# Opening phase of the block kernel: DMA issue queues, issue-order edges, memory key/value weight prefetch, and step layout of the input normalisation

A Trainium2 kernel in Tile, reviewed for correctness before it was run.

## The reference

~~~python
import math
import jax, jax.numpy as jnp
from jax import lax
import numpy as np
D_MODEL = 1024
BATCH = 1
SEQ = 1024
DEPTH = 1
MEM_LEN = 256
EPS = 1e-6
CHUNK = 64
SSD_D_INNER = D_MODEL
SSD_HEAD_DIM = 64
SSD_HEADS = SSD_D_INNER // SSD_HEAD_DIM
SSD_GROUPS = 2
SSD_STATE = 128
SSD_CONV = 4
SSD_CONV_CH = SSD_D_INNER + 2 * SSD_GROUPS * SSD_STATE
DT_MIN = 1e-3
DT_MAX = 1e-1
GLA_HEADS = 4
GLA_DK = D_MODEL // 2
GLA_DV = D_MODEL
GLA_HEAD_K = GLA_DK // GLA_HEADS
GLA_HEAD_V = GLA_DV // GLA_HEADS
GLA_GATE_RANK = 16
GLA_TAU = 16.0
XATTN_HEADS = 4
XATTN_HEAD_DIM = D_MODEL // XATTN_HEADS
D_FF = -((-8 * D_MODEL) // (3 * 256)) * 256
IN_SIZES = (SSD_D_INNER, SSD_CONV_CH, SSD_HEADS,
            GLA_DK, GLA_DK, GLA_DV, GLA_DV, GLA_GATE_RANK,
            D_MODEL, D_MODEL)
IN_WIDTH = sum(IN_SIZES)
kernel_name = "hybrid_ssd_gla_gated_merge_block"
def rmsnorm(x, g):
    xf = x.astype(jnp.float32)
    y = xf * lax.rsqrt(jnp.mean(xf * xf, axis=-1, keepdims=True) + EPS)
    return (y * g.astype(jnp.float32)).astype(x.dtype)
def causal_dwconv(x, w, b):
    y = lax.conv_general_dilated(x, w, window_strides=(1,), padding=[(SSD_CONV - 1, 0)],
                                 dimension_numbers=('NWC', 'WIO', 'NWC'),
                                 feature_group_count=x.shape[-1])
    return y + b
def segsum_exp(a):
    L = a.shape[-1]
    cs = jnp.cumsum(a, axis=-1)
    mask = jnp.tril(jnp.ones((L, L), dtype=bool))
    diff = cs[..., :, None] - cs[..., None, :]
    return jnp.where(mask, jnp.exp(jnp.where(mask, diff, 0.0)), 0.0)
def ssd_mixer(z, xBC, dt_raw, conv_w, conv_b, dt_bias, A_log, D_skip, norm_g):
    Bsz, S, _ = z.shape
    nc = S // CHUNK
    G, R, P, N = SSD_GROUPS, SSD_HEADS // SSD_GROUPS, SSD_HEAD_DIM, SSD_STATE
    xBC = jax.nn.silu(causal_dwconv(xBC, conv_w, conv_b)).astype(jnp.float32)
    xs, Bm, Cm = jnp.split(xBC, [SSD_D_INNER, SSD_D_INNER + G * N], axis=-1)
    dt = jax.nn.softplus(dt_raw.astype(jnp.float32) + dt_bias.astype(jnp.float32))
    A = -jnp.exp(A_log.astype(jnp.float32))
    x_heads = xs.reshape(Bsz, S, SSD_HEADS, P)
    X = (x_heads * dt[..., None]).reshape(Bsz, nc, CHUNK, G, R, P)
    a = (dt * A).reshape(Bsz, nc, CHUNK, G, R).transpose(0, 3, 4, 1, 2)
    Bc = Bm.reshape(Bsz, nc, CHUNK, G, N)
    Cc = Cm.reshape(Bsz, nc, CHUNK, G, N)
    a_cs = jnp.cumsum(a, axis=-1)
    Lmat = segsum_exp(a)
    CB = jnp.einsum('bclgn,bcsgn->bcgls', Cc, Bc)
    y_diag = jnp.einsum('bcgls,bgrcls,bcsgrp->bclgrp', CB, Lmat, X)
    decay_states = jnp.exp(a_cs[..., -1:] - a_cs)
    states = jnp.einsum('bclgn,bgrcl,bclgrp->bcgrpn', Bc, decay_states, X)
    chunk_decay = jnp.exp(a_cs[..., -1])
    def chunk_step(state, inp):
        st_c, dec_c = inp
        return state * dec_c[..., None, None] + st_c, state
    init = jnp.zeros((Bsz, G, R, P, N), jnp.float32)
    _, prev = lax.scan(chunk_step, init, (jnp.moveaxis(states, 1, 0), jnp.moveaxis(chunk_decay, 3, 0)))
    prev = jnp.moveaxis(prev, 0, 1)
    y_off = jnp.einsum('bclgn,bcgrpn,bgrcl->bclgrp', Cc, prev, jnp.exp(a_cs))
    y = (y_diag + y_off).reshape(Bsz, S, SSD_HEADS, P) + D_skip.astype(jnp.float32)[:, None] * x_heads
    y = y.reshape(Bsz, S, SSD_D_INNER) * jax.nn.silu(z.astype(jnp.float32))
    y = rmsnorm(y.reshape(Bsz, S, G, SSD_D_INNER // G), norm_g.reshape(G, SSD_D_INNER // G))
    return y.reshape(Bsz, S, SSD_D_INNER).astype(z.dtype)
def gla_mixer(q, k, v, r, a1, w_a2, b_a, norm_g):
    Bsz, S, _ = q.shape
    nc = S // CHUNK
    H, dk, dv = GLA_HEADS, GLA_HEAD_K, GLA_HEAD_V
    log_alpha = jax.nn.log_sigmoid((a1 @ w_a2 + b_a).astype(jnp.float32)) / GLA_TAU
    qc = q.astype(jnp.float32).reshape(Bsz, nc, CHUNK, H, dk) * (dk ** -0.5)
    kc = k.astype(jnp.float32).reshape(Bsz, nc, CHUNK, H, dk)
    vc = v.astype(jnp.float32).reshape(Bsz, nc, CHUNK, H, dv)
    bcum = jnp.cumsum(log_alpha.reshape(Bsz, nc, CHUNK, H, dk), axis=2)
    b_last = bcum[:, :, -1:]
    q_t = qc * jnp.exp(bcum)
    k_t = kc * jnp.exp(-bcum)
    k_h = kc * jnp.exp(b_last - bcum)
    mask = jnp.tril(jnp.ones((CHUNK, CHUNK), dtype=bool))
    att = jnp.where(mask, jnp.einsum('bclhd,bcshd->bchls', q_t, k_t), 0.0)
    o_intra = jnp.einsum('bchls,bcshv->bclhv', att, vc)
    U = jnp.einsum('bclhd,bclhv->bchdv', k_h, vc)
    dec = jnp.exp(b_last[:, :, 0])
    def chunk_step(state, inp):
        u_c, d_c = inp
        return state * d_c[..., None] + u_c, state
    init = jnp.zeros((Bsz, H, dk, dv), jnp.float32)
    _, prev = lax.scan(chunk_step, init, (jnp.moveaxis(U, 1, 0), jnp.moveaxis(dec, 1, 0)))
    prev = jnp.moveaxis(prev, 0, 1)
    o_inter = jnp.einsum('bclhd,bchdv->bclhv', q_t, prev)
    o = (o_intra + o_inter).reshape(Bsz, S, H, dv)
    o = rmsnorm(o, norm_g).reshape(Bsz, S, GLA_DV)
    return (o * jax.nn.silu(r.astype(jnp.float32))).astype(q.dtype)
def hybrid_mixer(n, w_in, conv_w, conv_b, dt_bias, A_log, D_skip, ssd_norm,
                 gla_w_a2, gla_b_a, gla_norm, w_up_ssd, w_up_gla, w_o):
    proj = n @ w_in
    idx = np.cumsum(IN_SIZES)[:-1].tolist()
    z, xBC, dt_raw, q, k, v, r, a1, g_ssd, g_gla = jnp.split(proj, idx, axis=-1)
    y_ssd = ssd_mixer(z, xBC, dt_raw, conv_w, conv_b, dt_bias, A_log, D_skip, ssd_norm)
    y_gla = gla_mixer(q, k, v, r, a1, gla_w_a2, gla_b_a, gla_norm)
    merged = jax.nn.sigmoid(g_ssd) * (y_ssd @ w_up_ssd) + jax.nn.sigmoid(g_gla) * (y_gla @ w_up_gla)
    return merged @ w_o
def mem_cross_attention(n, m, w_xq, w_xkv, w_xo):
    Bsz, S, _ = n.shape
    q = (n @ w_xq).reshape(Bsz, S, XATTN_HEADS, XATTN_HEAD_DIM)
    k, v = jnp.split(m @ w_xkv, 2, axis=-1)
    k = k.reshape(Bsz, -1, XATTN_HEADS, XATTN_HEAD_DIM)
    v = v.reshape(Bsz, -1, XATTN_HEADS, XATTN_HEAD_DIM)
    s = jnp.einsum('bshd,bmhd->bhsm', q, k).astype(jnp.float32) * (XATTN_HEAD_DIM ** -0.5)
    p = jax.nn.softmax(s, axis=-1).astype(v.dtype)
    o = jnp.einsum('bhsm,bmhd->bshd', p, v).reshape(Bsz, S, D_MODEL)
    return o @ w_xo
def swiglu(n, w_ffn_in, w_ffn_out):
    g, u = jnp.split(n @ w_ffn_in, 2, axis=-1)
    return (jax.nn.silu(g) * u) @ w_ffn_out
def setup_inputs(seed: int = 0) -> dict:
    key = jax.random.key(seed)
    ks = jax.random.split(key, 26)
    f32 = jnp.float32
    L = DEPTH
    def nrm(k, shape, scale):
        return jax.random.normal(k, shape, f32) * scale
    def gain(k, shape):
        return 1.0 + 0.02 * jax.random.normal(k, shape, f32)
    dt = jnp.exp(jax.random.uniform(ks[6], (L, SSD_HEADS), f32, math.log(DT_MIN), math.log(DT_MAX)))
    dt_bias = dt + jnp.log(-jnp.expm1(-dt))
    A_log = jnp.log(jax.random.uniform(ks[7], (L, SSD_HEADS), f32, 1.0, 16.0))
    return {
        "x": jax.random.normal(ks[0], (BATCH, SEQ, D_MODEL), f32),
        "mem": jax.random.normal(ks[1], (BATCH, MEM_LEN, D_MODEL), f32),
        "norm_mix": gain(ks[2], (L, D_MODEL)),
        "w_in": nrm(ks[3], (L, D_MODEL, IN_WIDTH), D_MODEL ** -0.5),
        "ssd_conv_w": nrm(ks[4], (L, SSD_CONV, 1, SSD_CONV_CH), SSD_CONV ** -0.5),
        "ssd_conv_b": nrm(ks[5], (L, SSD_CONV_CH), 0.02),
        "ssd_dt_bias": dt_bias,
        "ssd_A_log": A_log,
        "ssd_D": 1.0 + 0.1 * jax.random.normal(ks[8], (L, SSD_HEADS), f32),
        "ssd_norm": gain(ks[9], (L, SSD_D_INNER)),
        "gla_w_a2": nrm(ks[10], (L, GLA_GATE_RANK, GLA_DK), GLA_GATE_RANK ** -0.5),
        "gla_b_a": nrm(ks[11], (L, GLA_DK), 0.02),
        "gla_norm": gain(ks[12], (L, GLA_HEAD_V)),
        "w_up_ssd": nrm(ks[13], (L, SSD_D_INNER, D_MODEL), SSD_D_INNER ** -0.5),
        "w_up_gla": nrm(ks[14], (L, GLA_DV, D_MODEL), GLA_DV ** -0.5),
        "w_o": nrm(ks[15], (L, D_MODEL, D_MODEL), D_MODEL ** -0.5),
        "norm_xattn": gain(ks[16], (L, D_MODEL)),
        "norm_mem": gain(ks[17], (L, D_MODEL)),
        "w_xq": nrm(ks[18], (L, D_MODEL, D_MODEL), D_MODEL ** -0.5),
        "w_xkv": nrm(ks[19], (L, D_MODEL, 2 * D_MODEL), D_MODEL ** -0.5),
        "w_xo": nrm(ks[20], (L, D_MODEL, D_MODEL), D_MODEL ** -0.5),
        "norm_ffn": gain(ks[21], (L, D_MODEL)),
        "w_ffn_in": nrm(ks[22], (L, D_MODEL, 2 * D_FF), D_MODEL ** -0.5),
        "w_ffn_out": nrm(ks[23], (L, D_FF, D_MODEL), D_FF ** -0.5),
        "norm_final": gain(ks[24], (D_MODEL,)),
    }
def reference(x, mem, norm_mix, w_in, ssd_conv_w, ssd_conv_b, ssd_dt_bias, ssd_A_log, ssd_D, ssd_norm,
              gla_w_a2, gla_b_a, gla_norm, w_up_ssd, w_up_gla, w_o, norm_xattn, norm_mem, w_xq, w_xkv,
              w_xo, norm_ffn, w_ffn_in, w_ffn_out, norm_final):
    h = x
    for i in range(DEPTH):
        h = h + hybrid_mixer(rmsnorm(h, norm_mix[i]), w_in[i], ssd_conv_w[i], ssd_conv_b[i], ssd_dt_bias[i],
                             ssd_A_log[i], ssd_D[i], ssd_norm[i], gla_w_a2[i], gla_b_a[i], gla_norm[i],
                             w_up_ssd[i], w_up_gla[i], w_o[i])
        h = h + mem_cross_attention(rmsnorm(h, norm_xattn[i]), rmsnorm(mem, norm_mem[i]),
                                    w_xq[i], w_xkv[i], w_xo[i])
        h = h + swiglu(rmsnorm(h, norm_ffn[i]), w_ffn_in[i], w_ffn_out[i])
    return rmsnorm(h, norm_final)
_drawn_inputs = setup_inputs
def setup_inputs(seed=0):
    import zlib
    import numpy as np
    out = dict(_drawn_inputs(seed))
    spreads = {}
    factors = {'norm_mix': 2.714,
     'ssd_conv_b': 3.782,
     'ssd_norm': 5.675,
     'gla_b_a': 8.0,
     'gla_norm': 8.0,
     'norm_xattn': 8.0,
     'norm_mem': 8.0,
     'norm_ffn': 11.496,
     'norm_final': 8.116,
     'ssd_D': 8.0}
    for name, (base, spread) in spreads.items():
        noise = np.random.default_rng([zlib.crc32(name.encode()), seed]).standard_normal(out[name].shape)
        drawn = base * np.exp(spread * noise) if base else spread * noise
        out[name] = __import__('jax').numpy.asarray(drawn.astype(out[name].dtype))
    for name, factor in factors.items():
        out[name] = (out[name] * factor).astype(out[name].dtype)
    return out
~~~

## The kernel before

This version passed the check below.

Parts that the change does not touch are left out, as marked.

~~~python
import math
from contextlib import ExitStack
import concourse.bass as bass
import concourse.tile as tile
from concourse import mybir
from concourse._compat import with_exitstack
from concourse.masks import make_identity
F32 = mybir.dt.float32
F32R = mybir.dt.float32r
I32 = mybir.dt.int32
AF = mybir.ActivationFunctionType
ALU = mybir.AluOpType
AX = mybir.AxisListType
P = 128
TOK = 1024
D = 1024
NB = D // P
HALF = TOK // 2
MEM = 256
EPS = 1e-6
Z0, XBC0, DT0, Q0, K0, V0, R0, A0, GS0, GG0 = 0, 1024, 2560, 2576, 3088, 3600, 4624, 5648, 5664, 6688
D_FF = 2816
KP = D_FF // 256
CH = 128
NCH = TOK // CH
NH = 16
GH = 8
TAU = 16.0
XSC = 256 ** -0.5
QSC = 128 ** -0.5
PRIO = 1000
AHEAD = 200
CHAIN = ("B11", "B21", "T1", "B22", "T2", "T3", "T4")
SPACED = ("B11", "T1", "T2", "B21", "T3", "B22", "T4")
LATE = ("B11", "T1", "T2", "B22", "T3", "B21", "T4")
class Tensor:
    def __init__(s, e, now):
        s.e, s.now = e, now
    def matmul(s, o, x, y, **kw):
        s.now[0] += math.prod(y.shape[1:]) / 2400 * (1 if y.dtype == F32R else 4)
        return s.e.matmul(o, x, y, **kw)
    def transpose(s, o, x, i):
        s.now[0] += x.shape[0] / 600
        return s.e.transpose(o, x, i)
class Meter:
    def __init__(s, e, now, fixed, each):
        s.e, s.now, s.fixed, s.each, s.t = e, now, fixed, each, 0.0
    def after(s, ap):
        return max(s.t, s.now[0]) + s.fixed + s.each * math.prod(ap.shape[1:])
    def __getattr__(s, name):
        f = getattr(s.e, name)
# ... lines 52 to 56 left out
def block_kernel(ctx: ExitStack, tc: tile.TileContext, t: dict, out: bass.AP):
    nc = tc.nc
    now = [0.0]
    PE, ACT, SP = Tensor(nc.tensor, now), nc.scalar, nc.sync
    DVE, POOL = Meter(nc.vector, now, 0.06, 1.04e-3), Meter(nc.gpsimd, now, 0.08, 2.25e-3)
    shared = [False]
    def either(ap, slack=0.0):
        return POOL if shared[0] and POOL.after(ap) - slack < DVE.after(ap) else DVE
    def pool(name, bufs=1, space=None, stack=None, **kw):
        kw |= {"reuse_waits": "tile"} if space is None else {"space": space}
        return (stack or ctx).enter_context(tc.tile_pool(name=name, bufs=bufs, **kw))
# ... lines 68 to 73 left out
    def dram(name, *shape):
        return dr.tile(list(shape), F32, name=name, tag=name)
    xT_d = dram("xT_d", D, TOK)
    h1_d = dram("h1_d", D, TOK)
    h2_d = dram("h2_d", D, TOK)
    xbc_d = dram("xbc_d", 1536, TOK)
    xD_d = dram("xD_d", D, TOK)
    sz_d = dram("sz_d", D, TOK)
    q_d = dram("q_d", 512, TOK)
    k_d = dram("k_d", 512, TOK)
    bd_d = dram("bd_d", 512, TOK)
    sr_d = dram("sr_d", D, TOK)
    v_d = dram("v_d", TOK, D)
    gs_d = dram("gs_d", D, TOK)
    gg_d = dram("gg_d", D, TOK)
    ys_d = dram("ys_d", D, TOK)
    yg_d = dram("yg_d", D, TOK)
    act_d = dram("act_d", 7 * D_FF // 2, HALF)
    kT_d = dram("kT_d", D, MEM)
    vm_d = dram("vm_d", MEM, D)
    cs_d = dram("cs_d", P, P)
    def acc():
        return ps.tile([P, 512], F32, name="acc", tag="acc", bufs=4)
    def bank(dt=F32):
        return ps.tile([P, 512], dt, name="bank", tag="bank", bufs=4)
# ... lines 99 to 102 left out
    ALL = slice(0, HALF)
    half = lambda j: slice(j * HALF, (j + 1) * HALF)
    opst, auxst = ExitStack(), ExitStack()
    slots = {}
    def open_slots(key, n, stack):
        slots[key] = (pool(f"sl{len(slots)}{key}", n, stack=stack), n)
    def slot(key, shape=(P, 2, TOK), dt=F32, name="sl"):
        pl, n = slots[key]
        return pl.tile(list(shape), dt, name=name, tag="sl", bufs=n)
    open_slots("op", 14, opst)
    open_slots("aux", 4, auxst)
    sums = {}
    ident = cp.tile([P, P], F32, name="ident")
    make_identity(nc, ident)
    triu = cp.tile([P, P], F32, name="triu")
    ones = cp.tile([P, P], F32, name="ones")
    POOL.memset(ones, 1.0)
    POOL.affine_select(out=triu, in_=ones, pattern=[[1, P]], compare_op=ALU.is_ge, fill=0.0, base=0,
                       channel_multiplier=-1)
    mhalf = cp.tile([P, 8], F32, name="mhalf")
    POOL.memset(mhalf, -0.5)
    gcol, at = {}, 0
    cols = cp.tile([P, 2, 112], F32, name="cols")
    def load_rows(which, aps):
        rows = md.tile([P, P], F32, name=f"rows{which}")
        at = 0
        for name, ap in aps:
            n = math.prod(ap.shape) // P
            SP.dma_start(rows[at:at + n, :], ap.rearrange("(k p) -> k p", p=P))
            gcol[name] = which, at
            at += n
        def turn():
            p = bank()
            PE.transpose(p[:, :at], rows[:at, :], ident[:at, :at])
            DVE.tensor_copy(cols[:, which, :at], p[:, :at])
        return turn
    turn_first = load_rows(0, (("norm_mem", t["norm_mem"]), ("norm_mix", t["norm_mix"])))
    mt = slot("op", name="mt")
    SP.dma_start(mt, t["mem"].rearrange("(a p) d -> p a d", p=P))
    def col(name, i=0):
        which, at = gcol[name]
        return cols[:, which, at + i:at + i + 1]
    dcol = md.tile([P, NB], F32, name="dcol")
    dtb = md.tile([P, NH], F32, name="dtb")
    alog = md.tile([P, NH], F32, name="alog")
    def late_constants():
        drow = md.tile([P, NH], F32, name="drow")
        SP.dma_start(drow, t["ssd_D"].partition_broadcast(P))
        SP.dma_start(dtb, t["ssd_dt_bias"].partition_broadcast(P))
        SP.dma_start(alog, t["ssd_A_log"].partition_broadcast(P))
        for a in range(2):
            POOL.tensor_copy(dcol[a * 64:(a + 1) * 64, :],
                             drow[a * 64:(a + 1) * 64].rearrange("p (j a) -> p a j", a=2)[:, a])
    def rsqrt(o, v, scale):
        DVE.tensor_scalar(o, v, scale, EPS, ALU.mult, ALU.add)
        POOL.tensor_tensor(o, o, mhalf[:, :o.shape[1]], ALU.pow)
    diag = [cp.tile([P, P], F32, name=f"diag{i}") for i in range(2)]
    def spread(p, r, n):
        for c in range(n):
            d = diag[c % len(diag)]
            DVE.tensor_scalar(d, ident, r[:, c:c + 1], None, ALU.mult)
            PE.matmul(p[:, c * P:(c + 1) * P], ones, d, start=True, stop=True)
    def split(src, hi, lo, e=None, neg=False):
        if neg:
            ACT.activation(hi, src, AF.Copy, scale=-1.0)
            return DVE.scalar_tensor_tensor(lo, src, -1.0, hi, ALU.mult, ALU.subtract)
        ACT.activation(hi, src, AF.Copy)
        sub(e or DVE, lo, src, hi)
    def plus(dst, src):
        return nc.gpsimd.dma_start(out=dst, in_=src, accum_op=ALU.add)
    def wring():
        return [wp.tile([P, 640], F32R, name=n, tag=n, bufs=3)[:, :528] for n in ("whi", "wlo")]
    class Operands:
        PLAN = {"B11": (((0, 0),), (0, 0), None),
                "B21": (((1, 0),), (1, 0), None),
                "T1": (((0, 1),), (0, 0), (sub, (0, 1), (0, 0))),
                "B22": (((1, 1),), (1, 1), None),
                "T2": ((), (0, 0), (sub, (1, 1), (0, 0))),
                "T3": ((), (0, 1), (sub, (1, 1), (0, 1))),
                "T4": ((), (1, 0), (sub, (1, 0), (0, 0)))}
        MIXED = PLAN | {"T3": ((), (1, 1), (sub, (1, 1), (0, 1))),
# ... lines 184 to 198 left out
        def build(s, hb, kh, first):
            blk = hb if callable(hb) else lambda o, j: hb[o][:, half(j)]
            for name in s.order:
                new, of, comb = s.plan[name]
# ... lines 203 to 220 left out
    class Unit:
        BANK = {"B11": "c", "T2": "c", "T3": "c", "T4": "c", "T1": "w", "B22": "w", "B21": "x"}
        def __init__(s, W, row0, c0, kh=4, post=None, key="aux", okey=None, side=None):
            s.W, s.row0, s.c0, s.kh, s.post, s.key, s.okey, s.side = W, row0, c0, kh, post, key, okey or key, side or key
            s.raw = s.S = None
        def load(s):
            if s.raw is None:
                s.raw = slot(s.key, (P, 2 * s.kh, 256), name="raw")
                SP.dma_start(s.raw, s.W[s.row0:s.row0 + 256 * s.kh, s.c0:s.c0 + 256].rearrange("(k p) c -> p k c", p=P))
        def a(s, i, j):
            return s.raw[:, j * s.kh:(j + 1) * s.kh, i * P:(i + 1) * P]
        def left(s, name):
            A11, A12, A21, A22 = s.a(0, 0), s.a(0, 1), s.a(1, 0), s.a(1, 1)
            e = either(A11, 2.0)
            if name == "T1":
                s.S = sums[s.side].tile([P, s.kh, P], F32, name="sa", tag="sa", bufs=2)
# ... lines 237 to 246 left out
        def q(s, i, j):
            return s.o[:, i, half(j)]
        def fin(s, i, j):
            if s.post:
                posts[(s, i, j)] = None
        def step(s, name, B, cs=ALL, again=False):
# ... lines 253 to 259 left out
            else:
                with ahead():
                    src = s.left(name)
                    hi, lo = wring()
                    s.w = wh, wl = [x[:, :kh * P].rearrange("p (k c) -> p k c", c=P) for x in (hi, lo)]
                    split(src, wh, wl)
            xh, xl = B[name]
            key = s.BANK[name]
            fresh = key not in s.banks
            if fresh:
                s.banks[key] = acc()
# ... lines 271 to 278 left out
        def evac(s, name, p, cs):
            q = lambda i, j: s.q(i, j ^ s.swap)[:, cs]
            with ahead():
                if name == "B11":
                    ACT.activation(q(0, 0), p, AF.Copy)
                elif name == "B21":
                    add(DVE, q(0, 0), p, q(0, 0))
                elif name == "T1":
                    ACT.activation(q(1, 1), p, AF.Copy)
                elif name == "T2":
                    ACT.activation(q(0, 1), p, AF.Copy)
                elif name == "T3":
                    add(DVE, q(1, 1), p, q(1, 1))
                elif name == "B22":
                    add(DVE, q(0, 1), p, q(0, 1))
                else:
                    ACT.activation(q(1, 0), p, AF.Copy)
            s.done(name, cs)
        def done(s, name, cs=ALL):
# ... lines 298 to 311 left out
    def settled(us):
        return lambda k, j, ap: settle(us[k // 2], k % 2, j)
    def group(units, B, then=(), nxt=None, frm=6, products=7, built=0):
        for u in units:
# ... lines 316 to 334 left out
    def run(main, *rest, prio=0):
        owed = [0.0] * len(rest)
        for _ in main:
            for i, (g, rate) in enumerate(rest):
                owed[i] += rate
                while owed[i] >= 1.0:
                    owed[i] -= 1.0
                    with tc.high_priority(offset=prio):
                        next(g, None)
    def chain(gs):
# ... lines 345 to 352 left out
    def store_rows(dst, func=None):
        def mk(base):
            def post(i, j, ap):
                if func is not None:
                    ACT.activation(ap, ap, func)
                SP.dma_start(dst[base + i * P:base + (i + 1) * P, half(j)], ap)
            return post
        return mk
    def w_in_units(c0, n, mk):
        return [Unit(t["w_in"], 0, c0 + 256 * u, post=mk(256 * u)) for u in range(n)]
    class Stats:
        def __init__(s, pl, tag="sq", bufs=1):
            s.pl, s.tag, s.bufs = pl, tag, bufs
            s.sum = pl.tile([P, TOK], F32, name="ssum", tag="ssum", bufs=1)
            s.r = cp.tile([P, NCH], F32, name="rstd", tag="rstd", bufs=2)
            s.n = [0, 0]
        def take(s, j, ap, cs=ALL):
            dst = s.sum[:, half(j)][:, cs]
            if s.n[j] == 0:
                ACT.activation(dst, ap, AF.Square)
            else:
                q = s.pl.tile([P, HALF], F32, name="sq", tag=s.tag, bufs=s.bufs)[:, cs]
                ACT.activation(q, ap, AF.Square)
                add(either(q), dst, dst, q)
            s.n[j] += 1
        def close(s, j, cs=range(4)):
            p = bank()
            for c in cs:
                PE.matmul(p[:, c:c + 1], s.sum[:, (4 * j + c) * P:(4 * j + c + 1) * P], ones[:, :1], start=True, stop=True)
            rsqrt(s.r[:, 4 * j + cs[0]:4 * j + cs[-1] + 1], p[:, cs[0]:cs[-1] + 1], 1.0 / D)
        def rows(s, j):
            p = bank()
            spread(p, s.r[:, 4 * j:4 * j + 4], 4)
            ACT.activation(s.sum[:, half(j)], p, AF.Copy)
    st1 = ExitStack()
    vp = pool("vp", 1, stack=st1)
    rbc = vp.tile([P, TOK], F32, name="rbc")
    st0 = ExitStack()
    stg = pool("stg", 3, stack=st0)
    w_in = t["w_in"]
    HW = 264
    xt, kv_raw, vraw = [None] * 4, {}, {}
    dta = vp.tile([P, NB, 2 * NH], F32, name="dta")
    kv_cols = list(range(D, 2 * D, 256)) + list(range(0, D, 256))
    def load_kv_w(n):
        kv_raw[n] = slot("op", (P, NB, 256), name="raw")
        SP.dma_start(kv_raw[n], t["w_xkv"][:, kv_cols[n]:kv_cols[n] + 256].rearrange("(k p) c -> p k c", p=P))
    def load_x(a):
        xt[a] = slot("op", name="xt")
        SP.dma_start(xt[a], t["x"][a * 256:(a + 1) * 256, :].rearrange("(a p) d -> p a d", p=P))
    def load_dta():
        for n, c0 in enumerate((DT0, A0)):
            SP.dma_start(dta[:, :, n * NH:(n + 1) * NH], w_in[:, c0:c0 + NH].rearrange("(k p) c -> p k c", p=P))
    def load_v(pr, parts):
        for h, i in parts:
            if (pr, h) not in vraw:
                vraw[pr, h] = vp.tile([P, 4, 2 * HW], F32, name="vraw", tag=f"vraw{h}")
            r_, c0 = vraw[pr, h], V0 + 512 * pr + 256 * i
            SP.dma_start(r_[:, :, i * HW:i * HW + 256],
                         w_in[512 * h:512 * h + 512, c0:c0 + 256].rearrange("(k p) c -> p k c", p=P))
            POOL.tensor_copy(r_[:, :, i * HW + 256:(i + 1) * HW],
                             dta[:, 4 * h:4 * h + 4, pr * NH + 8 * i:pr * NH + 8 * i + 8])
    load_kv_w(0)
    load_x(0)
    load_x(1)
    load_kv_w(1)
    load_kv_w(2)
    load_dta()
    load_v(0, ((0, 0),))
    load_x(2)
    load_x(3)
    load_v(0, ((1, 0), (0, 1), (1, 1)))
    hs = [slot("aux", name="hs") for _ in range(4)]
    blocks = lambda ss: [b[:, i] for b in ss for i in range(2)]
    hb = blocks(hs)
    xr = md.tile([P, NCH], F32, name="xr")
    mss = md.tile([P, 2], F32, name="mss")
    mh = slot("op", (P, NB, MEM), F32R, name="mh")
    ml = slot("op", (P, NB, MEM), F32R, name="ml")
    def square(src, s):
        ACT.activation(stg.tile([P, TOK], mybir.dt.bfloat16, name="junk", tag="junk", bufs=1), src, AF.Square, accum_out=s)
    turn_first()
    for k in range(NB):
        p = bank()
        for a in range(2):
            PE.transpose(p[:, a * P:(a + 1) * P], mt[:, a, k * P:(k + 1) * P], ident)
        ACT.activation(mh[:, k], p[:, :MEM], AF.Copy, scale=col("norm_mem", k))
        DVE.scalar_tensor_tensor(ml[:, k], p[:, :MEM], col("norm_mem", k), mh[:, k], ALU.mult, ALU.subtract)
    for a in range(2):
        square(mt[:, a], mss[:, a:a + 1])
    rsqrt(mss, mss, 1.0 / D)
    mbc = md.tile([P, MEM], F32, name="mbc")
    def kv_unit(n):
        c0 = kv_cols[n]
        if n not in kv_raw:
            load_kv_w(n)
        raw = kv_raw[n]
        p = bank()
        for kk in range(4):
            with ahead():
                hi, lo = wring()
                hv = hi[:, :512].rearrange("p (k c) -> p k c", c=256)
                lv = lo[:, :512].rearrange("p (k c) -> p k c", c=256)
                split(raw[:, 2 * kk:2 * kk + 2, :], hv, lv, either(lo))
            for i in range(2):
                o = p[:, i * 256:(i + 1) * 256]
                for k2 in range(2):
                    k = 2 * kk + k2
                    for m, (x, y) in enumerate(((hv, mh), (lv, mh), (hv, ml))):
                        w_, m_ = x[:, k2, :], y[:, k, :]
                        a, b = (w_[:, i * P:(i + 1) * P], m_) if c0 < D else (m_[:, i * P:(i + 1) * P], w_)
                        PE.matmul(o, a, b, start=i == 0 and k == 0 and m == 0, stop=k == 7 and m == 2,
                                  skip_group_check=True)
            yield
        s = stg.tile([P, 2, 256], F32, name="kvs", tag="st", bufs=2)
        pv = p.rearrange("p (i c) -> p i c", c=256)
        if c0 < D:
            mul(DVE, s, pv, mbc.unsqueeze(1).to_broadcast([P, 2, MEM]))
            SP.dma_start(kT_d[c0:c0 + 256, :].rearrange("(i p) m -> p i m", p=P), s)
        else:
            for i in range(2):
                ACT.activation(s[:, i], pv[:, i], AF.Copy, scale=mss[:, i:i + 1])
            SP.dma_start(vm_d[:, c0 - D:c0 - D + 256].rearrange("(i p) c -> p i c", p=P), s)
    def x_half(j):
        for c in range(4 * j, 4 * j + 4):
            square(xt[c // 2][:, c % 2], xr[:, c:c + 1])
        rsqrt(xr[:, 4 * j:4 * j + 4], xr[:, 4 * j:4 * j + 4], 1.0 / D)
        yield
        p = bank()
        spread(p, xr[:, 4 * j:4 * j + 4], 4)
        ACT.activation(rbc[:, half(j)], p, AF.Copy)
        yield
        for k in range(NB):
            p = bank()
            for a in range(4):
                c = 4 * j + a
                PE.transpose(p[:, a * P:(a + 1) * P], xt[c // 2][:, c % 2, k * P:(k + 1) * P], ident)
            raw = stg.tile([P, HALF], F32, name="xs", tag="xs", bufs=3)
            ACT.activation(raw, p, AF.Copy)
            DVE.scalar_tensor_tensor(hb[k][:, half(j)], p, col("norm_mix", k), rbc[:, half(j)], ALU.mult, ALU.mult)
            SP.dma_start(xT_d[k * P:(k + 1) * P, half(j)], raw)
            yield
    def mem_rows():
        p = bank()
        spread(p, mss, 2)
        DVE.tensor_copy(mbc, p[:, :MEM])
    turn_rest = load_rows(1, (("norm_xattn", t["norm_xattn"]), ("norm_ffn", t["norm_ffn"]),
                              ("ssd_norm", t["ssd_norm"]), ("conv_b", t["ssd_conv_b"]), ("conv_w", t["ssd_conv_w"]),
                              ("b_a", t["gla_b_a"]), ("gla_norm", t["gla_norm"])))
    run(chain(kv_unit(n) for n in range(3)), (x_half(0), 1.0))
    mem_rows()
    B = Operands(hb, 4)
    dt_t = md.tile([P, NCH, NH], F32, name="dt_t")
    a1_t = md.tile([P, NCH, NH], F32, name="a1_t")
    def v_steps():
        for pr in range(2):
            if pr:
                load_v(pr, ((0, 0), (1, 0), (0, 1), (1, 1)))
            rr = [vraw[pr, h] for h in range(2)]
            A11, A21 = rr[0][:, :, :HW], rr[0][:, :, HW:]
            A12, A22 = rr[1][:, :, :HW], rr[1][:, :, HW:]
            s = {ij: vp.tile([P, 4, HW], F32, name="vq", tag=f"vq{ij[0]}{ij[1]}") for ij in
                 ((0, 0), (0, 1), (1, 0), (1, 1))}
            small = (dt_t, a1_t)[pr]
            def vfin(i, j, ap):
                SP.dma_start(v_d[half(j), 512 * pr + 256 * i:512 * pr + 256 * i + 256]
                             .rearrange("(a p) c -> p a c", p=P), ap[:, :, :256])
                POOL.tensor_copy(small[:, 4 * j:4 * j + 4, 8 * i:8 * i + 8], ap[:, :, 256:])
            sa = vp.tile([P, 4, HW], F32, name="vsa", tag="vsa")
            for n, name in enumerate(CHAIN):
                parts = []
                with ahead():
                    e = either(A11, 2.0)
                    if name == "T1":
# ... lines 527 to 541 left out
                for a4 in range(4):
# ... lines 543 to 550 left out
                    g = lambda i, j: s[i, j][:, a4, :]
                    with ahead():
                        if n == 0:
                            ACT.activation(g(1, 0), p, AF.Copy)
                        elif n == 1:
                            ACT.activation(g(0, 0), p, AF.Copy)
                        else:
                            ij = ((1, 1), (0, 1), (0, 1), (1, 1), (1, 0))[n - 2]
# ... lines 559 to 566 left out
    for n in range(4):
        next(vg)
        for g, m in ((xg, 3), (kg, 1)):
            for _ in range(m):
                next(g, None)
    turn_rest()
    run(vg, (kg, 1.4))
    late_constants()
# ... lines 575 to 579 left out
    cs = md.tile([P, P], F32, name="cs")
    dec = md.tile([P, P], F32, name="dec")
    ec = md.tile([P, P], F32, name="ec")
    dtv = md.tile([P, NCH, NH], F32, name="dtv")
    ebm = md.tile([P, 4, NCH], F32, name="ebm")
    ebl = md.tile([P, 4, NCH], F32, name="ebl")
    ewl = md.tile([P, 4, NCH], F32, name="ewl")
    def conv(u, unit):
        cv = cvp.tile([P, 2, TOK], F32, name="cv", tag="cv", bufs=2)
        for i in range(2):
            b = 2 * u + i
            row, c = unit.o[:, i], cv[:, i]
            tap = lambda m: col("conv_w", m * 12 + b)
            ACT.activation(c, row, AF.Identity, bias=col("conv_b", b), scale=tap(3))
            for m in range(3):
                s_ = 3 - m
                DVE.scalar_tensor_tensor(c[:, s_:], row[:, :TOK - s_], tap(m), c[:, s_:], ALU.mult, ALU.add)
                yield
            ACT.activation(c, c, AF.Silu)
            SP.dma_start(xbc_d[b * P:(b + 1) * P, :], c)
            if b < NB:
                ACT.activation(row, c, AF.Copy, scale=dcol[:, b:b + 1])
                SP.dma_start(xD_d[b * P:(b + 1) * P, :], row)
    def ssd_prep():
        bc = lambda r_: r_.unsqueeze(1).to_broadcast([P, NCH, NH])
        xb = gp.tile([P, NCH, NH], F32, name="xb", tag="xb")
        add(DVE, xb, dt_t, bc(dtb))
        ACT.activation(dtv, xb, AF.Softplus)
        ea = gp.tile([P, NH], F32, name="ea", tag="ea")
        ACT.activation(ea, alog, AF.Exp)
        a = gp.tile([P, NCH, NH], F32, name="adt", tag="adt")
        DVE.scalar_tensor_tensor(a, dtv, -1.0, bc(ea), ALU.mult, ALU.mult)
# ... lines 612 to 617 left out
        ct = gp.tile([P, P], F32, name="ct", tag="ct")
# ... lines 619 to 625 left out
    def gla_prep():
        nb = gp.tile([P, 4], F32, name="nb", tag="nb")
        DVE.tensor_scalar(nb, cols[:, 1, gcol["b_a"][1]:gcol["b_a"][1] + 4], -1.0, None, ALU.mult)
        w3, wa2 = (gp.tile([48, 512], d, name=n, tag=n) for n, d in (("w3", F32), ("wa2", F32R)))
        for i in range(3):
            SP.dma_start(w3[16 * i:16 * i + 16], t["gla_w_a2"])
        ACT.activation(wa2, w3, AF.Copy)
        sub(DVE, wa2[32:48], w3[32:48], wa2[32:48])
        a3 = gp.tile([P, NCH, 48], F32R, name="a3", tag="a3")
        ACT.activation(a3[:, :, 0:16], a1_t, AF.Copy)
        ACT.activation(a3[:, :, 32:48], a1_t, AF.Copy)
        sub(DVE, a3[:, :, 16:32], a1_t, a3[:, :, 0:16])
        idr = gp.tile([P, P], F32R, name="idr", tag="idr")
        ACT.activation(idr, ident, AF.Copy)
        a1T = gp.tile([48, TOK], F32R, name="a1T", tag="a1T")
        keep = gp.tile([P, TOK], F32, name="keep", tag="keep")
        POOL.memset(keep, 1.0)
        for c in range(NCH):
            POOL.memset(keep[:, c * CH:c * CH + 1], 0.0)
        for j in range(2):
            p = bank()
# ... lines 647 to 650 left out
        sp = gp.tile([P, 4, TOK], F32, name="gx", tag="gx")
        y_ = gp.tile([P, 4, TOK], F32, name="gy", tag="gy")
        for h in range(4):
            for j in range(2):
                p = bank()
                PE.matmul(p, wa2[:, h * P:(h + 1) * P], a1T[:, half(j)], start=True, stop=True)
                ACT.activation(sp[:, h, half(j)], p, AF.Softplus, bias=nb[:, h:h + 1], scale=-1.0)
            if h % 2:
                yield
        for h in range(4):
# ... lines 661 to 665 left out
            SP.dma_start(bd_d[h * P:(h + 1) * P, :], x)
            POOL.tensor_copy(ebm[:, h], bm.rearrange("p c o -> p (c o)"))
            POOL.tensor_copy(ebl[:, h], bl.rearrange("p c o -> p (c o)"))
            POOL.tensor_copy(ewl[:, h], xv[:, :, CH - 1:CH].rearrange("p c o -> p (c o)"))
            yield
        for e in (ebm, ebl, ewl):
            ACT.activation(e, e, AF.Exp, scale=-1.0 / TAU)
        yield
    xu = [Unit(w_in, 0, XBC0 + 256 * u) for u in range(6)]
# ... lines 675 to 696 left out
    state = [sp_.tile([P, GH, 64], F32, name=f"state{g}", tag=f"state{g}") for g in range(2)]
    for g in range(2):
        POOL.memset(state[g], 0.0)
    dt_h = dtv.rearrange("p c h -> p (c h)")
    class SSD:
# ... lines 702 to 705 left out
        def load(s):
            g, tk = s.g, s.tk
            s.L = sp_.tile([P, 12, CH], F32, name="xz", tag="xz", bufs=2)
            SP.dma_start(s.L[:, 0:4], xbc_d[g * 512:(g + 1) * 512, tk].rearrange("(k p) s -> p k s", p=P))
            s.BC = sp_.tile([P, 2, CH], F32, name="bc", tag="bc", bufs=2)
# ... lines 711 to 713 left out
            s.csb = sp_.tile([P, GH, CH], F32, name="csb", tag="csb", bufs=2)
            SP.dma_start(s.csb.rearrange("p h s -> p (h s)"),
                         cs_d[s.i0:s.i0 + GH, :].rearrange("h s -> (h s)").partition_broadcast(P))
            SP.dma_start(s.L[:, 8:12], xD_d[g * 512:(g + 1) * 512, tk].rearrange("(k p) s -> p k s", p=P))
            SP.dma_start(s.L[:, 4:8], sz_d[g * 512:(g + 1) * 512, tk].rearrange("(k p) s -> p k s", p=P))
        def lay(s):
# ... lines 720 to 722 left out
            s.cbm = sp_.tile([P, CH], F32, name="cbm", tag="cbm", bufs=2)
            mul(DVE, s.cbm, p[:, :P], triu)
            s.bt = sp_.tile([P, P], F32, name="bt", tag="bt", bufs=2)
            ACT.activation(s.bt, p[:, P:2 * P], AF.Copy)
            p = bank()
            for k in range(4):
                PE.transpose(p[:, k * P:(k + 1) * P], s.L[:, k], ident)
            s.xd = sp_.tile([P, GH, 64], F32, name="xd", tag="xd", bufs=2)
            mul(DVE, s.xd, p.rearrange("p (h d) -> p h d", d=64), s.heads(dt_h, 64))
        def decay(s):
            s.e = sp_.tile([P, GH, CH], F32, name="e", tag="e", bufs=2)
            for h in range(GH):
                ACT.activation(s.e[:, h], s.csb[:, h], AF.Relu, bias=cs[:, s.i0 + h:s.i0 + h + 1], scale=-1.0)
            ACT.activation(s.e, s.e, AF.Exp, scale=-1.0)
            ACT.activation(s.csb, s.csb, AF.Exp)
            s.xc = sp_.tile([P, GH, 64], F32, name="xc", tag="xc", bufs=1)
            mul(POOL, s.xc, s.xd, s.heads(dec, 64))
            mul(DVE, s.csb, s.csb, s.BC[:, 1].unsqueeze(1).to_broadcast([P, GH, CH]))
            mul(DVE, s.e, s.e, s.cbm.unsqueeze(1).to_broadcast([P, GH, CH]))
        def scan(s):
# ... lines 743 to 751 left out
            PE.matmul(p, s.bt, s.xc.rearrange("p h d -> p (h d)"), start=True, stop=True)
            mul(POOL, st, st, s.heads(ec, 64))
            add(DVE, st, p.rearrange("p (h d) -> p h d", d=64), st)
        def gate(s):
            s.y = sp_.tile([P, 4, CH], F32, name="y", tag="y", bufs=3)
            add(DVE, s.y, s.L[:, 8:12], s.py.rearrange("p (k s) -> p k s", s=CH))
            mul(POOL, s.y, s.y, s.L[:, 4:8])
            sq = s.L[:, 0:4]
            ACT.activation(sq, s.y, AF.Square)
            add(DVE, sq[:, 0:2], sq[:, 0:2], sq[:, 2:4])
            s.rd = sp_.tile([P, CH], F32, name="rd", tag="rd", bufs=2)
            add(DVE, s.rd, sq[:, 0], sq[:, 1])
        def stat(s):
            p = bank()
            PE.matmul(p[:, :1], s.rd, ones[:, :1], start=True, stop=True)
            s.rs = sp_.tile([P, 1], F32, name="rs", tag="rs", bufs=2)
            rsqrt(s.rs, p[:, :1], 1.0 / 512)
        def turn(s):
            diag[0], diag[1] = diag[1], diag[0]
            s.d = diag[0]
            DVE.tensor_scalar(s.d, ident, s.rs, None, ALU.mult)
        def norm(s):
            p = bank()
            PE.matmul(p[:, :P], ones, s.d, start=True, stop=True)
            for k in range(4):
                DVE.scalar_tensor_tensor(s.y[:, k], s.y[:, k], col("ssd_norm", s.g * 4 + k), p[:, :P],
                                         ALU.mult, ALU.mult)
            SP.dma_start(ys_d[s.g * 512:(s.g + 1) * 512, s.tk].rearrange("(k p) s -> p k s", p=P), s.y)
# ... lines 780 to 820 left out
    S = gl.tile([P, 4, 256], F32, name="S", tag="S")
    POOL.memset(S, 0.0)
    attm = [gl.tile([P, 4, CH], F32, name=f"attm{i}", tag=f"attm{i}") for i in range(2)]
    for i in range(2):
        POOL.memset(attm[i], 0.0)
    tri_i = triu.bitcast(I32)
    class GLA:
        def __init__(s, c):
            s.c, s.tk = c, slice(c * CH, (c + 1) * CH)
        def load(s):
            tk = s.tk
            s.qk = gl.tile([P, 8, CH], F32, name="qk", tag="qk", bufs=2)
            SP.dma_start(s.qk[:, 0:4], q_d[:, tk].rearrange("(k p) s -> p k s", p=P))
            SP.dma_start(s.qk[:, 4:8], k_d[:, tk].rearrange("(k p) s -> p k s", p=P))
            s.bd = gl.tile([P, 4, CH], F32, name="bd", tag="bd", bufs=1)
            SP.dma_start(s.bd, bd_d[:, tk].rearrange("(k p) s -> p k s", p=P))
            s.v = gl.tile([P, D], F32, name="v", tag="v", bufs=2)
            SP.dma_start(s.v, v_d[tk, :])
            s.sr = gl.tile([P, 8, CH], F32, name="sr", tag="sr", bufs=2)
            SP.dma_start(s.sr, sr_d[:, tk].rearrange("(k p) s -> p k s", p=P))
            ACT.activation(s.sr, s.sr, AF.Silu)
        def decay(s):
            e = gl.tile([P, 4, CH], F32, name="e", tag="e", bufs=1)
            ACT.activation(e, s.bd, AF.Exp, scale=-1.0 / TAU)
            DVE.scalar_tensor_tensor(s.qk[:, 0:4], s.qk[:, 0:4], QSC, e, ALU.mult, ALU.mult)
            ACT.activation(s.bd, s.bd, AF.Exp, scale=1.0 / TAU)
            mul(DVE, s.qk[:, 4:8], s.qk[:, 4:8], s.bd)
        def attend(s):
# ... lines 849 to 852 left out
            s.kt = gl.tile([P, 512], F32, name="kt", tag="kt", bufs=1)
            ACT.activation(s.kt, pk, AF.Copy)
            s.am = attm[s.c % 2]
            DVE.copy_predicated(s.am, tri_i.unsqueeze(1).to_broadcast([P, 4, CH]), pa.rearrange("p (h s) -> p h s", s=CH))
        def start(s):
            s.sm = gl.tile([P, 4, 256], F32, name="sm", tag="sm", bufs=1)
# ... lines 859 to 871 left out
        def out(s):
# ... lines 873 to 877 left out
            s.o = gl.tile([P, 4, 256], F32, name="o", tag="o", bufs=1)
            ss = gl.tile([P, 4], F32, name="ss", tag="ss", bufs=2)
            for h in range(4):
                ACT.activation(s.o[:, h], ov(h), AF.Square, accum_out=ss[:, h:h + 1])
            rsqrt(ss, ss, 1.0 / 256)
            for h in range(4):
                ACT.activation(s.o[:, h], ov(h), AF.Copy, scale=ss[:, h:h + 1])
# ... lines 885 to 928 left out
    HOME = ("aux", "aux", "m", "m")
    QUADS = ((0, 0), (1, 1), (0, 1), (1, 0))
    def ga():
        return rp.tile([P, HALF], F32, name="ga", tag="ga")
    def quad(src, base, i, j):
        q = ga()
        SP.dma_start(q, src[base + i * P:base + (i + 1) * P, half(j)])
        return q
    turn_ring = [0]
    def early(src, o, j):
        turn_ring[0] ^= 1
        n = ("whi", "wlo")[turn_ring[0]]
        q = wp.tile([P, 640], F32, name=n, tag=n, bufs=3)[:, :HALF]
        SP.dma_start(q, src[o * P:(o + 1) * P, half(j)])
        return q
    class Grid:
        def __init__(s, keys):
            s.keys, s.t = dict(zip(QUADS, keys)), {}
        def quadrant(s, i, j):
            if (i, j) not in s.t:
                s.t[i, j] = slot(s.keys[i, j], (P, 4, HALF), name="X")
            return s.t[i, j]
        def load(s, src, i, j):
            SP.dma_start(s.quadrant(i, j), src[i * HALF:(i + 1) * HALF, half(j)].rearrange("(k p) s -> p k s", p=P))
        def __call__(s, o, j):
            return s.quadrant(o // 4, j)[:, o % 4]
    class Product:
        RAW = {"B11": (0, 0), "T1": (1, 0), "B21": (0, 1), "T4": (1, 1)}
        RIGHT = {"B11": ((0, 0), None), "T1": ((0, 0), (sub, (0, 0), (0, 1))), "T2": ((0, 0), (add, (1, 1), (0, 0))),
# ... lines 958 to 1033 left out
    FIRST = {0: (0, 0), 1: (1, 1), 2: (0, 1), 6: (1, 0)}
    LAST = {3: (0, 1), 4: (1, 1), 5: (0, 0), 6: (1, 0)}
    def ahead_of(src, when, func=None, apart=()):
        got = {}
        def before(n, late):
# ... lines 1039 to 1097 left out
    xsc = cp.tile([P, NCH], F32, name="xsc")
# ... lines 1099 to 1127 left out
    DEPTH = 2
# ... lines 1129 to 1141 left out
    def load_kv(h):
        es = [rp.tile([P, 2, 256], F32, name="ga", tag="ga") for _ in range(2)]
# ... lines 1144 to 1150 left out
    diag.extend(rp.tile([P, P], F32, name=f"diag{i}", tag=f"diag{i}", bufs=1) for i in (2, 3))
    x_ffn = Grid(HOME)
    xo = Product(t["w_xo"], x_xo, 0, *residual(r_xo, x_ffn, h2_d, u_xo_stats, "norm_ffn", True), pre_xo)
    class Att:
        def __init__(s, n, h, j):
            s.n, s.h, s.j = n, h, j
        def score(s, a2):
# ... lines 1158 to 1172 left out
            mx = cp.tile([P, 2], F32, name="mx", tag="mx", bufs=3)
# ... lines 1174 to 1176 left out
            sm = cp.tile([P, 2], F32, name="sm", tag="sm", bufs=3)
# ... lines 1178 to 1233 left out
    for u in range(D_FF // 256):
        def gpost(i, j, ap):
            mul(either(ap), ap, ap, rbc2[:, half(j)])
            ACT.activation(ap, ap, AF.Silu)
            mul(either(ap), ap, ap, rbc2[:, half(j)])
        gate = Unit(t["w_ffn_in"], 0, 256 * u, post=gpost, key="aux")
        up = Unit(t["w_ffn_in"], 0, D_FF + 256 * u, key="m")
        def upost(i, j, ap, u=u, g=gate, v=up, have=set(), did=set()):
            o = g.q(i, j)
            mul(either(ap), o, o, ap)
            have.add((u, i, j))
            def put(name, src):
                r0 = (LATE.index(name) * KP + u) * P
                SP.dma_start(act_d[r0:r0 + P, :], src)
# ... lines 1248 to 1264 left out
    B = Operands(x_ffn, 4, order=("B22", "T3", "B11", "T1", "T2", "B21", "T4"), plan=Operands.MIXED)
# ... lines 1266 to 1298 left out
    gains = [rp.tile([P, HALF], F32, name="ga", tag="ga") for _ in range(2)]
# ... lines 1300 to 1303 left out
    LEFT = {"B11": (0, 0), "B21": (0, 1), "T3": (0, 0), "T4": (1, 1)}
# ... lines 1305 to 1440 left out
_INS = ['x', 'mem', 'norm_mix', 'w_in', 'ssd_conv_w', 'ssd_conv_b', 'ssd_dt_bias', 'ssd_A_log', 'ssd_D', 'ssd_norm',
        'gla_w_a2', 'gla_b_a', 'gla_norm', 'w_up_ssd', 'w_up_gla', 'w_o', 'norm_xattn', 'norm_mem', 'w_xq', 'w_xkv',
        'w_xo', 'norm_ffn', 'w_ffn_in', 'w_ffn_out', 'norm_final']
_FLAT = {'norm_mix', 'ssd_conv_w', 'ssd_conv_b', 'ssd_dt_bias', 'ssd_A_log', 'ssd_D', 'ssd_norm', 'gla_b_a', 'gla_norm',
         'norm_xattn', 'norm_mem', 'norm_ffn', 'norm_final'}
def kernel(**inputs):
# ... lines 1447 to 1451 left out
    for name in _INS:
# ... lines 1453 to 1455 left out
        args[name] = nc.dram_tensor(f"in_{name}_dram", a.shape, mybir.dt.from_np(a.dtype), kind="ExternalInput").ap()
    out = nc.dram_tensor("out_0_dram", (TOK, D), F32, kind="ExternalOutput").ap()
# ... lines 1458 to 1462 left out
~~~

## The change

The change smooths the opening phase, where the memory keys and values are projected while the input is normalised and transposed. Small constant loads and the transposed-input stores move from the SP queue to the GpSimd queue. The memory statistics and the second batch of constant rows are placed behind chosen instructions with `tc.issue_after`. Each key/value weight block is fetched one unit ahead, and the row-factor spread in `x_half` is cut into smaller steps so that it interleaves better with the projection.

~~~diff
--- before.py
+++ after.py
@@ -122,14 +122,14 @@
     mhalf = cp.tile([P, 8], F32, name="mhalf")
     POOL.memset(mhalf, -0.5)
     gcol, at = {}, 0
     cols = cp.tile([P, 2, 112], F32, name="cols")
-    def load_rows(which, aps):
+    def load_rows(which, aps, e=SP):
         rows = md.tile([P, P], F32, name=f"rows{which}")
         at = 0
         for name, ap in aps:
             n = math.prod(ap.shape) // P
-            SP.dma_start(rows[at:at + n, :], ap.rearrange("(k p) -> k p", p=P))
+            e.dma_start(rows[at:at + n, :], ap.rearrange("(k p) -> k p", p=P))
             gcol[name] = which, at
             at += n
         def turn():
             p = bank()
@@ -146,20 +146,20 @@
     dtb = md.tile([P, NH], F32, name="dtb")
     alog = md.tile([P, NH], F32, name="alog")
     def late_constants():
         drow = md.tile([P, NH], F32, name="drow")
-        SP.dma_start(drow, t["ssd_D"].partition_broadcast(P))
-        SP.dma_start(dtb, t["ssd_dt_bias"].partition_broadcast(P))
-        SP.dma_start(alog, t["ssd_A_log"].partition_broadcast(P))
+        nc.gpsimd.dma_start(drow, t["ssd_D"].partition_broadcast(P))
+        nc.gpsimd.dma_start(dtb, t["ssd_dt_bias"].partition_broadcast(P))
+        nc.gpsimd.dma_start(alog, t["ssd_A_log"].partition_broadcast(P))
         for a in range(2):
             POOL.tensor_copy(dcol[a * 64:(a + 1) * 64, :],
                              drow[a * 64:(a + 1) * 64].rearrange("p (j a) -> p a j", a=2)[:, a])
     def rsqrt(o, v, scale):
         DVE.tensor_scalar(o, v, scale, EPS, ALU.mult, ALU.add)
-        POOL.tensor_tensor(o, o, mhalf[:, :o.shape[1]], ALU.pow)
+        return POOL.tensor_tensor(o, o, mhalf[:, :o.shape[1]], ALU.pow)
     diag = [cp.tile([P, P], F32, name=f"diag{i}") for i in range(2)]
-    def spread(p, r, n):
-        for c in range(n):
+    def spread(p, r, n, c0=0):
+        for c in range(c0, n):
             d = diag[c % len(diag)]
             DVE.tensor_scalar(d, ident, r[:, c:c + 1], None, ALU.mult)
             PE.matmul(p[:, c * P:(c + 1) * P], ones, d, start=True, stop=True)
     def split(src, hi, lo, e=None, neg=False):
@@ -429,24 +429,26 @@
     mss = md.tile([P, 2], F32, name="mss")
     mh = slot("op", (P, NB, MEM), F32R, name="mh")
     ml = slot("op", (P, NB, MEM), F32R, name="ml")
     def square(src, s):
-        ACT.activation(stg.tile([P, TOK], mybir.dt.bfloat16, name="junk", tag="junk", bufs=1), src, AF.Square, accum_out=s)
+        junk = stg.tile([P, TOK], mybir.dt.bfloat16, name="junk", tag="junk", bufs=1)
+        return ACT.activation(junk, src, AF.Square, accum_out=s)
     turn_first()
     for k in range(NB):
         p = bank()
         for a in range(2):
             PE.transpose(p[:, a * P:(a + 1) * P], mt[:, a, k * P:(k + 1) * P], ident)
-        ACT.activation(mh[:, k], p[:, :MEM], AF.Copy, scale=col("norm_mem", k))
+        i = ACT.activation(mh[:, k], p[:, :MEM], AF.Copy, scale=col("norm_mem", k))
         DVE.scalar_tensor_tensor(ml[:, k], p[:, :MEM], col("norm_mem", k), mh[:, k], ALU.mult, ALU.subtract)
-    for a in range(2):
-        square(mt[:, a], mss[:, a:a + 1])
-    rsqrt(mss, mss, 1.0 / D)
+    with tc.issue_after(i.ins):
+        for a in range(2):
+            square(mt[:, a], mss[:, a:a + 1])
+    factors = rsqrt(mss, mss, 1.0 / D)
     mbc = md.tile([P, MEM], F32, name="mbc")
     def kv_unit(n):
         c0 = kv_cols[n]
-        if n not in kv_raw:
-            load_kv_w(n)
+        if 2 <= n < 7:
+            load_kv_w(n + 1)
         raw = kv_raw[n]
         p = bank()
         for kk in range(4):
             with ahead():
@@ -477,10 +479,13 @@
         for c in range(4 * j, 4 * j + 4):
             square(xt[c // 2][:, c % 2], xr[:, c:c + 1])
         rsqrt(xr[:, 4 * j:4 * j + 4], xr[:, 4 * j:4 * j + 4], 1.0 / D)
         yield
+        yield
         p = bank()
-        spread(p, xr[:, 4 * j:4 * j + 4], 4)
+        spread(p, xr[:, 4 * j:4 * j + 4], 2)
+        yield
+        spread(p, xr[:, 4 * j:4 * j + 4], 4, 2)
         ACT.activation(rbc[:, half(j)], p, AF.Copy)
         yield
         for k in range(NB):
             p = bank()
@@ -489,17 +494,19 @@
                 PE.transpose(p[:, a * P:(a + 1) * P], xt[c // 2][:, c % 2, k * P:(k + 1) * P], ident)
             raw = stg.tile([P, HALF], F32, name="xs", tag="xs", bufs=3)
             ACT.activation(raw, p, AF.Copy)
             DVE.scalar_tensor_tensor(hb[k][:, half(j)], p, col("norm_mix", k), rbc[:, half(j)], ALU.mult, ALU.mult)
-            SP.dma_start(xT_d[k * P:(k + 1) * P, half(j)], raw)
+            nc.gpsimd.dma_start(xT_d[k * P:(k + 1) * P, half(j)], raw)
             yield
     def mem_rows():
         p = bank()
         spread(p, mss, 2)
         DVE.tensor_copy(mbc, p[:, :MEM])
-    turn_rest = load_rows(1, (("norm_xattn", t["norm_xattn"]), ("norm_ffn", t["norm_ffn"]),
-                              ("ssd_norm", t["ssd_norm"]), ("conv_b", t["ssd_conv_b"]), ("conv_w", t["ssd_conv_w"]),
-                              ("b_a", t["gla_b_a"]), ("gla_norm", t["gla_norm"])))
+    with tc.issue_after(factors.ins):
+        turn_rest = load_rows(1, (("norm_xattn", t["norm_xattn"]), ("norm_ffn", t["norm_ffn"]),
+                                  ("ssd_norm", t["ssd_norm"]), ("conv_b", t["ssd_conv_b"]),
+                                  ("conv_w", t["ssd_conv_w"]), ("b_a", t["gla_b_a"]), ("gla_norm", t["gla_norm"])),
+                              nc.gpsimd)
     run(chain(kv_unit(n) for n in range(3)), (x_half(0), 1.0))
     mem_rows()
     B = Operands(hb, 4)
     dt_t = md.tile([P, NCH, NH], F32, name="dt_t")
~~~

## The check

The check is the build for the chip, then a run in the instruction-level simulator with its race detector on. The run must end, and the outputs must be finite and agree with the reference within bounds. The ways it can end:

A. it passes
B. a data race: two accesses to the same memory (SBUF, PSUM or DRAM) that nothing orders, a PSUM bank conflict among them
C. a semaphore race: a wait that different increments can meet, or an increment or clear that is not ordered with a wait and can change what the wait sees
D. deadlock or hang: instructions wait on each other for ever, whether the build finds the cycle, the simulator stops, or the run times out
E. NaN or inf turns up in an output or on the way
F. wrong values: finite, but they differ from the reference by more than the check allows
G. a read of memory that was never written or still holds another tile's data, or an access out of bounds
H. the build refuses the kernel: no space, an operand or instruction that the hardware rules do not allow, or a check of the builder such as low-precision accumulation
I. the chip stops the program with an error

## The review, before the run

**Step counts of `x_half`.** This is the most delicate count in the change, because nothing drains the generator afterwards. It had ten yields: one after `rsqrt`, one after `rbc`, and eight for `k`. It now has twelve: two after `rsqrt`, one between the two spreads, one after `rbc`, and eight.
- For half 0, `run(chain(kv_unit(n) for n in range(3)), (x_half(0), 1.0))` gives 3 units × 4 yields = 12 advances. The twelfth performs `k = 7`.
- For half 1, `for n in range(4)` with `(xg, 3)` also gives 12, assuming `xg` is `x_half(1)`, whose definition is not shown. The slack is gone, but every `hb` block is written.
- The V steps of those four trips are product B11, block (0, 0), half 0 only. The first product on half 1 is T1, at about the ninth V step. A hidden operand build running much further ahead would now see fewer finished blocks, since 9 advances give `k` up to 4 instead of 6. The shown plan does not suggest one.

**Weight prefetch.** `if 2 <= n < 7: load_kv_w(n + 1)` loads 3 through 7 once each. Blocks 0 to 2 are loaded up front, and `kv_cols` has 8 entries. Units run in order, so `kv_raw[n]` exists when it is read.

**Slots of "op" (14).** The initial writers are mt, three weights, four x tiles, mh and ml, which makes 10. The early kv3 makes 11, and B11's hi and lo make 13.
- - After the four trips of `for n in range(4)`, mt, kv0 to kv2 and all x tiles are dead in code order.
- From there the peak is mh, ml, two weight blocks and the operand pairs built so far. At rate 1.4, unit 6 runs around V steps 11 to 14, with four pairs built: 4 + 8 = 12. Even one pair ahead gives 14.
- The old version held mh, ml and kv7 later, when at least as many pairs existed. With pairs that bounds the operands at 10 slots, so the extra prefetched block fits. No slot cycle follows.

**PSUM.** `p` in `x_half` now lives across one yield. Live banks are one for the kv unit, one for `x_half`, and at most one for a V step, against `bufs=4`. `spread(p, r, 2)` then `spread(p, r, 4, 2)` covers columns 0,1 then 2,3. Each is a complete `start=True, stop=True` group on disjoint columns. The Trainium skill's PSUM page says a start clears bits and not data, so the first two blocks survive. `diag` alternates 0,1,0,1 as before, and Tile orders its reuse.

**Issue edges.** The squares queue behind the last `mh` activation, which does not depend on them. The row DMAs queue behind the pow in `rsqrt(mss, ...)`, which does not depend on the rows. Neither edge closes a cycle, and neither replaces a data dependency.

**Returned instructions.** `i` comes from `nc.scalar` directly. `factors` comes through `Meter.__getattr__`, whose wrapper body is not shown. If that wrapper drops the result, `factors.ins` raises at build. The `Tensor` wrappers return their results, and the omitted lines have room for a returning wrapper. This place deserves the least trust.

**DMA moves.** `raw` (tag "xs", three buffers) is written by ScalarE and read by the GpSimd DMA. Tile tracks that read before slot reuse and tracks `xT_d` as a DRAM tile before later loads. `drow`, `dtb`, `alog` and `rows1` are also tiles with tracked readers. None of these DMAs transposes or touches PSUM, so the software queue is legal here; `plus` already uses it. The partition broadcast is a repeated source, which is allowed. `rows1` holds 8+8+8+12+48+4+2 = 90 rows, within `cols`' 112.

**Ordering of `mss` and `mbc`.** Units 0 to 3 use `mss`, which is finished before any unit. Units 4 to 7 use `mbc`, which `mem_rows()` writes after unit 2. This is unchanged.

**Numerics.** No operand, scale or rounding changes.

Chances: A 87%, B 1.5%, C 1%, D 2.5%, E 0.5%, F 1%, G 2%, H 4%, I 0.5%.

Forecast: A

## The result

The version passed the check. It also gave the right result on a Trainium2 chip.

## Which parts matter

Each of these was run through the same check:

- the change without its part at lines 131 to 152 (from `SP.dma_start(rows[at:at + n, :], ap.rearrange("(k p) -> k p", p=P))`) of the kernel before: passed the check
- the change without its part at lines 493 to 501 (from `SP.dma_start(xT_d[k * P:(k + 1) * P, half(j)], raw)`) of the kernel before: passed the check

## Why

The riskiest place is the length of `x_half`, because nothing in the code shown drains that generator later. The new body yields twice after `rsqrt`, once between the two `spread` calls, once after `rbc`, and eight times in the `k` loop, which makes twelve.

For half 0, `run(chain(kv_unit(n) for n in range(3)), (x_half(0), 1.0))` gives one advance per yield of three units with four yields each, so twelve, if `chain`, whose body is not shown, passes on each yield. The twelfth advance runs `k = 7`. For half 1, `((xg, 3), (kg, 1))` over `range(4)` also gives twelve, if `xg` is `x_half(1)`. A thirteenth yield ahead of the last block would have left the last block of `hb` and the last rows of `xT_d` unwritten, and later readers would have met memory that was never written (not run).

The PSUM bank `p` in `x_half` now stays live across a yield. For half 0, the third advance takes the bank and spreads columns 0 and 1, and the fourth spreads columns 2 and 3 and evacuates. Between those two advances the main generator runs only the `kk = 3` step of unit 0, which writes that unit's own bank and allocates none. The four products in `p` are single matmuls with `start=True, stop=True` on disjoint columns. The Trainium skill's PSUM page says a start clears written-bits and leaves data in place, so nothing is lost. Had the second call omitted `c0`, it would only have repeated columns 0 and 1. Had it begun at 3, column block 2 would have been stale (not run).

The weight prefetch keeps its bookkeeping. Units 0 to 2 are loaded up front, and `if 2 <= n < 7: load_kv_w(n + 1)` loads 3 to 7 once each, in the units that run just before. Without the upper bound, unit 7 would use index 8, a ninth entry that `kv_cols` lacks. The extra block also needs a place among the 14 "op" slots. The build found no cycle over slots, which settles that it fits.

The two `tc.issue_after` edges only add order on one engine. The squares follow the last `mh` activation, which reads neither `mss` nor `junk`. The row DMAs follow the `pow` on `mss`, which reads no row. Neither edge closes a cycle. An edge the other way round, with the `pow` behind something that needs the rows turned, could have done so (not run).

`factors.ins` needs the metered call to hand back an instruction. The successful build shows that it does.

The queue moves leave every data dependency in place. `raw`, `rows1`, `drow`, `dtb` and `alog` are tiles, and `xT_d` is a DRAM tile, so the waits follow from the accesses and not from the queue. Two runs bear this out. Returning the row and broadcast DMAs to `SP` passes. Returning the `xT_d` store and the `turn_rest` load to their old form, without the second edge, also passes. So neither of those parts is needed for correctness, and neither does harm.

The evidence does not settle the step split, the prefetch or the first edge one by one, since no run leaves those out. How close the "op" slots come to full is not settled either.

## On a chip

The version was right on a Trainium2 chip. One thing the check does not show is time: the SBUF page of the Trainium skill says descriptors for GpSimd-issued DMAs can wait while VectorE holds the shared port pair. That may delay the moved stores, but it cannot unorder them while their waits are kept.

## The review in hindsight

The forecast of A was right. The deciding step was the count of twelve yields in `x_half` against twelve advances in each driver, together with the remark that "The slack is gone". The prefetch range and the check that neither edge closes a cycle closed the other main doubts.

The place it trusted least, the return value through `Meter.__getattr__`, turned out sound: the build would have stopped at `factors.ins` otherwise.

One weak point remains. The slot argument used an estimate of when unit 6 runs and of how many operand pairs exist then. It reached 12, or exactly 14 with one more pair ahead, and then leaned on a comparison with the old version. The conclusion held, but that step was less firm than the others.

## What to carry to other kernels

When yields are added to a generator that another loop advances a fixed number of times, count yields against advances for every driver, because a generator that is advanced too few times silently skips its tail. When a load is moved one step earlier, check the first and last index it covers and the slots it now holds. Moving a DMA to another issuing queue under Tile left the result intact here, and so did moving it back. For an issue-order edge, check that the instruction waited for does not depend, through data, slots or queue order, on those placed behind it, and do not count on the edge in place of a wait for data.
